# A change to a kernel

A Trainium2 kernel in Tile. Each change is traced through the code before it is run; then its result is given, and at the end why.

## The inputs

From the reference program:

~~~python
D_MODEL = 1024
BATCH = 1
SEQ = 512
DEPTH = 1
ATTN_HEADS = 8
ATTN_KV_HEADS = 2
ATTN_HEAD_DIM = 128
IDX_HEADS = 4
IDX_HEAD_DIM = 64
TOPK_MAX = 256
Q_BLOCK = 128
ROPE_THETA = 500000.0
ROPE_FRACTION = 4
SSD_EXPAND = 2
SSD_D_INNER = SSD_EXPAND * D_MODEL
SSD_HEAD_DIM = 64
SSD_HEADS = SSD_D_INNER // SSD_HEAD_DIM
SSD_GROUPS = 4
SSD_STATE = 128
SSD_CONV = 4
SSD_CHUNK = 128
SSD_CONV_CH = SSD_D_INNER + 2 * SSD_GROUPS * SSD_STATE
MEM_LEN = 256
MEM_HEADS = 4
MEM_HEAD_DIM = D_MODEL // MEM_HEADS
PEER_HEADS = 8
PEER_N_KEYS = 128
PEER_N_EXPERTS = PEER_N_KEYS * PEER_N_KEYS
PEER_KEY_DIM = 128
PEER_TOPK = 16
PEER_TOKEN_BLOCK = 128
N_BRANCHES = 2
EPS = 1e-6
IN_SPLIT_SIZES = (
    ATTN_HEADS * ATTN_HEAD_DIM,
    ATTN_KV_HEADS * ATTN_HEAD_DIM,
    ATTN_KV_HEADS * ATTN_HEAD_DIM,
    IDX_HEADS * IDX_HEAD_DIM,
    IDX_HEAD_DIM,
    IDX_HEADS,
    SSD_D_INNER,
    SSD_CONV_CH,
    SSD_HEADS,
    N_BRANCHES * D_MODEL,
)
DEPTH_2 = 2
DIFF_HEADS = 4
def setup_inputs(seed=0):
    out = dict(first_inputs(seed))
    for name, value in second_inputs(seed + 1).items():
        if name != "x":
            out[name + "_2"] = value
    for name, value in third_inputs(seed + 2).items():
        if name != "x":
            out[name + "_3"] = value
    return out
def setup_inputs(seed=0):
    import zlib
    import numpy as np
    out = dict(_drawn_inputs(seed))
    spreads = {}
    factors = {}
    for name, (base, spread) in spreads.items():
        noise = np.random.default_rng([zlib.crc32(name.encode()), seed]).standard_normal(out[name].shape)
        drawn = base * np.exp(spread * noise) if base else spread * noise
        out[name] = __import__('jax').numpy.asarray(drawn.astype(out[name].dtype))
    for name, factor in factors.items():
        out[name] = (out[name] * factor).astype(out[name].dtype)
    return out
~~~

## The kernel

This version passes the check below. Parts that the changes do not touch are left out, as marked.

~~~python
import math
from contextlib import ExitStack, contextmanager
import numpy as np
import concourse.bass as bass
import concourse.tile as tile
from concourse import mybir
F32 = mybir.dt.float32
F32R = mybir.dt.float32r
BF16 = mybir.dt.bfloat16
I32 = mybir.dt.int32
U32 = mybir.dt.uint32
AF = mybir.ActivationFunctionType
# ... lines 13 to 17 left out
T = 512
NT = 4
D = 1024
# ... lines 21 to 67 left out
def pack(I):
# ... lines 69 to 80 left out
    g["w_z"] = tpack(z, 512)
# ... lines 82 to 90 left out
    g["w_gates"] = fpack(w[:, 7012:])
    g["w_attn_branch"] = fpack(a["w_attn_branch"][0])
    ws = a["w_ssd_branch"][0].reshape(4, 512, 1024)
    g["w_ssd_branch"] = np.stack([
# ... lines 95 to 144 left out
    g["ln3"] = np.concatenate([a[f"ln{i}_{s}_3"] for i in (1, 2, 3) for s in ("g", "b")], axis=0)
    g.update(make_consts())
    return {k: np.ascontiguousarray(v) for k, v in g.items()}
class Build:
    def __init__(self, tc, A, out, ctx):
        self.tc, self.nc, self.A, self.out, self.ctx = tc, tc.nc, A, out, ctx
        p = lambda name, bufs, **k: ctx.enter_context(tc.tile_pool(name=name, bufs=bufs, **k))
# ... lines 152 to 168 left out
    def pools(self, **kw):
        with ExitStack() as st:
            ps = {}
            for name, spec in kw.items():
                bufs, side = spec if isinstance(spec, tuple) else (spec, None)
                k = {"side": side} if side else {}
                ps[name] = st.enter_context(
                    self.tc.tile_pool(name=name, bufs=bufs, reuse_waits="tile", **k))
            yield [ps[n] for n in kw] if len(ps) > 1 else ps[next(iter(kw))]
    def banks(self, **kinds):
        self.ps_open.close()
        self.kinds = kinds
        self.ps_pool = self.ps_open.enter_context(
            self.tc.tile_pool(name="ps", bufs=8, space=PSUM, reuse_waits="tile"))
    def psum(self, kind="pl"):
        return self.ps_pool.tile([128, 512], F32, name=kind, tag=kind, bufs=self.kinds[kind])
    def sm(self, n, tag, dt=F32):
        return self.small.tile([128, n], dt, name=tag, tag=tag)
    def pair(self, pool, shape, tag):
        return (pool.tile(shape, F32R, name=tag + "h", tag=tag + "h"),
                pool.tile(shape, F32R, name=tag + "l", tag=tag + "l"))
    def split(self, h, l, src):
        self.nc.scalar.activation(h, src, AF.Copy)
        self.nc.vector.tensor_sub(l, src, h.bitcast(F32))
    def wload(self, src, k, n):
        raw = self.raw.tile([128, 1024], F32, name="wr", tag="wr")
        rv = raw[:, :k * n].rearrange("p (k n) -> p k n", k=k)
        self.nc.sync.dma_start(rv, src)
        h, l = self.pair(self.wsp, [128, 1024], "w")
        self.split(h[:, :k * n], l[:, :k * n], raw[:, :k * n])
        return (h[:, :k * n].rearrange("p (k n) -> p k n", k=k),
                l[:, :k * n].rearrange("p (k n) -> p k n", k=k))
    def mm3(self, ps, a, b, start, stop):
        mm = self.nc.tensor.matmul
        mm(ps, a[0], b[0], start=start, stop=False)
        mm(ps, a[0], b[1], start=False, stop=False)
        mm(ps, a[1], b[0], start=False, stop=stop)
    def mm1(self, ps, a, b, start=True, stop=True):
        self.nc.tensor.matmul(ps, a, b, start=start, stop=stop)
    def g_lin_f(self, x, kt, wd, tiles, evac, n=512, c0=0):
        for i in tiles:
            w = self.wload(wd[i], kt, 128)
            ps = self.psum()
            m = 2 if self.fresh > 0 and n == 512 else 1
            self.fresh -= 1
            for j in range(0, n, n // m):
                c = slice(c0 + j, c0 + j + n // m)
                for k in range(kt):
                    self.mm3(ps[:, j:j + n // m], (w[0][:, k], w[1][:, k]), (x[0][:, k, c], x[1][:, k, c]),
                             k == 0, k == kt - 1)
            evac(i, ps[:, :n])
            yield
    def g_lin_t(self, x, kt, wd, blocks, nw, evac, tts=range(NT), xk=0):
        for i in blocks:
            ws = [self.wload(wd[i, j], 2, nw) for j in range(kt // 2)]
            for t in tts:
                ps = self.psum()
                for k in range(kt):
                    w = ws[k // 2]
                    c = slice(t * 128, t * 128 + 128)
                    self.mm3(ps[:, :nw], (x[0][:, xk + k, c], x[1][:, xk + k, c]),
                             (w[0][:, k % 2], w[1][:, k % 2]), k == 0, k == kt - 1)
                evac(i, t, ps[:, :nw])
                yield
    def lin_f(self, *a, **k):
        for _ in self.g_lin_f(*a, **k):
            pass
    def lin_t(self, *a, **k):
        for _ in self.g_lin_t(*a, **k):
            pass
    def weave(self, main, fill, per):
        due = 0.0
        for _ in main:
            due += per
            while due >= 1.0:
                due -= 1.0
                next(fill, None)
        for _ in fill:
            pass
# ... lines 248 to 251 left out
    def xa(self):
        return self.pair(self.xap, [128, 8, 512], "xa")
# ... lines 254 to 256 left out
    def transposes(self, srcs, rows=128):
        ps = self.psum("pt")
        for i, s in enumerate(srcs):
            self.nc.tensor.transpose(ps[:rows, i * 128:(i + 1) * 128], s, self.ident)
        return ps[:rows, :len(srcs) * 128]
# ... lines 262 to 289 left out
    def layer_norm(self, src, dst, g, b, eps=1e-5):
        nc = self.nc
        st = self.small.tile([128, 2, 6], F32, name="bn", tag="bn")
        for i in range(2):
            nc.vector.bn_stats(st[:, i], src[:, i * 512:(i + 1) * 512])
        mv = self.sm(2, "mv")
        nc.vector.bn_aggr(mv, st)
# ... lines 297 to 299 left out
    def softmax(self, p, lg, scale, normalize=True):
# ... lines 301 to 303 left out
        nc.vector.tensor_scalar(m, m, -scale, None, op0=ALU.mult)
        nc.scalar.activation(p, lg, AF.Exp, bias=m, scale=scale, accum_out=s)
# ... lines 306 to 318 left out
    def ffn(self, x, name, evac):
        nc, A = self.nc, self.A
        g, u, d = A["ffn_g" + name], A["ffn_u" + name], A["ffn_d" + name]
        with self.pools(ffp=2, fft=3) as (fp, ft):
            for lo, n in [(0, 2)] + [(j, 4) for j in range(2, 22, 4)]:
                f = self.pair(fp, [128, 4, 512], "f")
                for i in range(n):
                    sg = ft.tile([128, 512], F32, name="sg")
                    pr = ft.tile([128, 512], F32, name="pr")
                    self.lin_f(x, 8, g, [lo + i], lambda _, ps: nc.scalar.activation(sg, ps, AF.Silu))
                    self.lin_f(x, 8, u, [lo + i], lambda _, ps: nc.vector.tensor_mul(pr, sg, ps))
                    self.split(f[0][:, i], f[1][:, i], pr)
                last = lo + n == 22
                ws = [[self.wload(d[h, lo // 2 + j], 2, 512) for j in range(n // 2)] for h in range(2)]
                order = [(t, h) for h in range(2) for t in range(NT)]
                for t, h in sorted(order) if last else order:
                    ps = self.psum()
                    c = slice(t * 128, t * 128 + 128)
                    for k in range(n):
                        w = ws[h][k // 2]
                        self.mm3(ps, (f[0][:, k, c], f[1][:, k, c]), (w[0][:, k % 2], w[1][:, k % 2]),
                                 k == 0, k == n - 1)
                    evac(t, h, lo == 0, last, ps)
    def t5_tiles(self, pool):
        nc, A = self.nc, self.A
        out = []
        with self.pools(t5=2) as tp:
# ... lines 346 to 351 left out
            for h in range(4):
                ps = self.psum()
# ... lines 354 to 360 left out
                out.append(b)
# ... lines 362 to 364 left out
    def diff_mix(self, x, mix, bias, c31):
        nc, A = self.nc, self.A
        with self.pools(da=1, dw=1, dq=2, ds=6, dt=2) as (da, dw, dq, ds, dtp):
# ... lines 368 to 385 left out
            def heads(h):
                q, k = self.pair(dq, [128, 512], "dq"), self.pair(dq, [128, 512], "dk")
                qk[h] = q, k
                yield from self.g_lin_f(x, 8, w, [h], lambda _, ps: self.split(q[0], q[1], ps))
                yield from self.g_lin_f(x, 8, w, [4 + h], lambda _, ps: self.split(k[0], k[1], ps))
            def gated_conv(i):
                z = dw.tile([128, 512], F32, name="gcz")
                y = dw.tile([128, 512], F32, name="gcy")
                yield from self.g_lin_f(x, 8, w, [12 + i], lambda _, ps: nc.scalar.activation(z, ps, AF.Copy))
                yield from self.g_lin_f(x, 8, w, [16 + i], lambda _, ps: nc.vector.tensor_mul(z, z, ps))
# ... lines 396 to 399 left out
                yield from self.g_lin_f(x, 8, w, [8 + i], lambda _, ps: nc.vector.tensor_mul(y, y, ps))
                self.split(mix[0][:, 4 + i], mix[1][:, 4 + i], y)
            def attention(h):
                q, k = qk.pop(h)
                a = dq.tile([128, 4, 128], F32, name="ao")
                for qb in range(NT):
# ... lines 406 to 408 left out
                    for m in range(2):
                        r = slice(64 * m, 64 * m + 64)
                        l = self.psum("pa")
                        w1 = max(n, 256)
                        self.mm3(l[:, :w1], (q[0][r, c], q[1][r, c]), (k[0][r, :w1], k[1][r, :w1]), True, True)
# ... lines 414 to 419 left out
                        ps.append((lg, self.softmax(lg[:, :n], lg[:, :n], 1.0, normalize=False)))
                    (p0, (s0, r0)), (p1, (_, r1)) = ps
# ... lines 422 to 424 left out
                    nc.scalar.activation(pt[:, :n], self.transposes([p0[:, s * 128:s * 128 + 128] for s in range(qb + 1)]), AF.Copy)
                    o = self.psum("po")
                    for s in range(qb + 1):
                        sc, hc = slice(s * 128, s * 128 + 128), slice(h * 128, h * 128 + 128)
                        self.mm1(o[:, :128], pt[:, sc], v[:, s, hc], s == 0, s == qb)
                    nc.scalar.activation(a[:, qb], o[:, :128], AF.Copy, scale=r0)
                    yield
# ... lines 432 to 439 left out
            self.lin_t(x, 8, A["w_even_v"], [0], 512, lambda _, t, ps: nc.scalar.activation(v[:, t], ps, AF.Copy))
            for _ in heads(0):
                pass
            def fill():
                for h in range(4):
                    if h < 3:
                        yield from heads(h + 1)
                    yield from gated_conv(h)
            def main():
                for h in range(4):
                    yield from attention(h)
            self.weave(main(), fill(), 1.34)
    def second_block(self, x):
        nc, A = self.nc, self.A
# ... lines 454 to 460 left out
        for layer in range(2):
# ... lines 462 to 465 left out
            xa = self.xa()
            self.rms_f(nrm, x, gain(4 * layer), xa)
# ... lines 468 to 470 left out
            with self.pools(mixp=1) as mp:
                if layer == 0:
                    mix = self.pair(mp, [128, 8, 512], "mix")
                    self.diff_mix(xa, mix, *bias)
                    wo = A["w_out_even"]
                else:
                    mix = self.sgu_mix(xa, gp)
                    wo = A["w_out_odd"]
                with self.pools(fo=1) as fo:
                    g = gain(4 * layer + 1)
                    f = fo.tile([128, 4, D], F32, name="f")
                    def evac(i, t, ps):
                        nc.scalar.activation(f[:, t, i * 512:(i + 1) * 512], ps, AF.Copy)
# ... lines 484 to 487 left out
            xa = self.xa()
            with self.pools(accp=1) as ap:
                self.rms_f(nrm, x, gain(4 * layer + 2), xa)
                g = gain(4 * layer + 3)
                acc = ap.tile([128, 4, D], F32, name="acc")
                def evac(t, h, first, last, ps):
                    o = acc[:, t, h * 512:(h + 1) * 512]
# ... lines 495 to 498 left out
                    if last and h == 1:
                        self.post_rms(nrm, acc[:, t], g, x, t)
                self.ffn(xa, str(layer), evac)
        whole.close()
    def sgu_mix(self, x, gp):
        nc, A = self.nc, self.A
        with self.pools(sg=1, sw=2) as (sg, sw):
            u = sg.tile([128, 4, D], F32, name="u")
            v = sg.tile([128, 4, D], F32, name="v")
            vp = self.pair(sg, [128, 4, D], "vp")
# ... lines 509 to 513 left out
            wp = self.pair(sg, [128, 8, 128], "swp")
# ... lines 515 to 517 left out
            def ev(i, t, ps):
                nc.scalar.activation(v[:, t, (i - 2) * 512:(i - 1) * 512], ps, AF.Gelu)
                if i == 3:
                    self.layer_norm(v[:, t], v[:, t], lg, lb)
                    self.split(vp[0][:, t], vp[1][:, t], v[:, t])
            def eu(i, t, ps):
                nc.scalar.activation(u[:, t, i * 512:(i + 1) * 512], ps, AF.Gelu)
            self.lin_t(x, 8, A["w_odd"], [2, 3], 512, ev)
            self.lin_t(x, 8, A["w_odd"], [0, 1], 512, eu)
            mix = self.xa()
            for g in range(8):
                c = slice(g * 128, g * 128 + 128)
                ps = self.psum()
                pv = ps.rearrange("p (n c) -> p n c", n=4)
                self.mm3(pv, (wp[0][:, g], wp[1][:, g]), (vp[0][:, :, c], vp[1][:, :, c]), True, True)
# ... lines 533 to 536 left out
                for n in range(4):
                    nc.scalar.activation(h[:, n], mt[:, n], AF.Copy)
                    nc.vector.tensor_sub(l[:, n], mt[:, n], h[:, n].bitcast(F32))
        return mix
    def g_branch(self, pool, gd, wb, out, done):
        nc = self.nc
        for i in range(0, 8, 2):
            w = self.wload(wb[i // 2].rearrange("p a k n -> p (a k) n"), 8, 128)
            for j in range(2):
                s = pool.tile([128, 512], F32, name="fo")
                nc.sync.dma_start(s, gd[i + j])
                ps = self.psum()
                for k in range(4):
                    self.mm3(ps, (w[0][:, 4 * j + k], w[1][:, 4 * j + k]), (out[0][:, k], out[1][:, k]), k == 0, k == 3)
                nc.vector.tensor_mul(s, s, ps)
                done(i + j, s)
                yield
    def g_gates(self, x, pool, wd, tiles, gd):
        def ev(i, ps):
            o = pool.tile([128, 512], F32, name="fo")
            self.nc.scalar.activation(o, ps, AF.Sigmoid)
            self.nc.sync.dma_start(gd[i], o)
        yield from self.g_lin_f(x, 8, wd, tiles, ev)
    def dilated(self, x, out, gates):
        nc, A = self.nc, self.A
        sc = 128.0 ** -0.5
        with self.pools(dc=1, dq=2, dl=3) as (dc, dq, dl):
# ... lines 564 to 568 left out
            def heads(h):
                q0, k0 = self.pair(dq, [128, 512], "q0"), self.pair(dq, [128, 512], "k0")
# ... lines 571 to 573 left out
                for i, (p0, p12) in enumerate(((q0, q12), (k0, k12))):
                    yield from self.g_lin_f(x, 8, A["w_dil_qk"], [6 * h + 3 * i], lambda _, ps: self.split(p0[0], p0[1], ps))
                    for g in range(2):
                        yield from self.g_lin_f(x, 8, A["w_dil_qk"], [6 * h + 3 * i + 1 + g],
                                                lambda _, ps: nc.scalar.activation(p12[:, g], ps, AF.Copy))
                yield from self.g_lin_t(x, 8, A["w_dil_v"], [h], 384, lambda _, t, ps: nc.scalar.activation(v[:, t], ps, AF.Copy))
            def attention(h):
                q0, k0, q12, k12, v = qkv.pop(h)
                slope = 2.0 ** (-8.0 * (h + 1) / 12.0)
                for r in range(NT):
                    c = slice(r * 128, r * 128 + 128)
                    a, b = self.psum("pa"), self.psum("pa")
                    self.mm3(a, (q0[0][:, c], q0[1][:, c]), k0, True, True)
                    for g in range(2):
                        self.mm1(b[:, g * 128:g * 128 + 128], q12[:, g, c], k12[:, g, c])
# ... lines 589 to 593 left out
                    nc.scalar.activation(pt[:, :512], self.transposes([lg[:, s * 128:s * 128 + 128] for s in range(4)]), AF.Copy)
                    nc.scalar.activation(pt[:, 512:], self.transposes([lg[:, s * 128:s * 128 + 128] for s in (4, 5)]), AF.Copy)
                    o = self.psum("po")
                    for s in range(6):
                        vt = v[:, s, :128] if s < 4 else v[:, r, (s - 3) * 128:(s - 2) * 128]
                        self.mm1(o[:, :128], vt, pt[:, s * 128:s * 128 + 128], s == 0, s == 5)
                    self.split(out[0][:, h, c], out[1][:, h, c], o[:, :128])
                    yield
            for _ in heads(0):
                pass
            for h in range(4):
                self.weave(attention(h), heads(h + 1) if h < 3 else gates, 10 / 4 if h < 3 else 2)
    def mla(self, x, out, fill):
        nc, A = self.nc, self.A
        with self.pools(ma=1, mb=2) as (ma, mb), ExitStack() as st:
# ... lines 609 to 611 left out
            cf = self.pair(ma, [128, 4, 512], "cf")
            kr = ma.tile([128, 4, 32], F32, name="kr")
            ot = ma.tile([128, 4, 512], F32, name="mot")
            with self.pools(mc=1, md=2) as (mc, md):
                g = self.bcast(mc, A["mla_norm"], 512, "mlag")
                ct = mc.tile([128, 4, 544], F32, name="ct")
                def ev(i, t, ps):
                    nc.scalar.activation(ct[:, t, i * 272:(i + 1) * 272], ps, AF.Copy)
                    if i == 0:
                        return
                    y = md.tile([128, 512], F32, name="cn")
                    for b in range(2):
                        c = slice(256 * b, 256 * b + 256)
                        r = self.rstd(self.sumsq(y[:, c], ct[:, t, c]), 256, 1e-5)
                        nc.vector.scalar_tensor_tensor(y[:, c], ct[:, t, c], r, g[:, c], op0=ALU.mult, op1=ALU.mult)
                    self.to_f(y, cf, t, nk=4)
                    nc.vector.tensor_copy(kr[:, t], ct[:, t, 512:544])
                    self.rope(mb, kr[:, t:t + 1], 1, 16, cs[:, 0, t], cs[:, 1, t], "rk")
                self.lin_t(x, 8, A["w_mla_in"], [0, 1], 272, ev)
            sc = 96.0 ** -0.5
            mt, mu, mp = st.enter_context(self.pools(mt=1, mu=2, mp=4))
            def main():
                for hb in range(2):
# ... lines 635 to 637 left out
                    def evq(i, t, ps):
                        nc.scalar.activation(q[:, t], ps.rearrange("p (h e) -> p h e", h=4), AF.Copy)
                        self.rope(mb, q[:, t, :, 64:], 4, 16, cs[:, 0, t], cs[:, 1, t], "rq")
                    def evk(i, t, ps):
                        pv = ps.rearrange("p (h e) -> p h e", h=4)
                        nc.scalar.activation(k[:, t, :, :64], pv[:, :, :64], AF.Copy)
                        nc.vector.tensor_copy(k[:, t, :, 64:], kr[:, t:t + 1].to_broadcast([128, 4, 32]))
                        nc.vector.tensor_copy(v[:, t], pv[:, :, 64:])
                    self.lin_t(cf, 2, A["w_uq"], [hb], 384, evq)
                    self.lin_t(cf, 2, A["w_ukv"], [hb], 512, evk, xk=2)
                    for h in range(4):
                        qk = []
                        for nm, s in (("mqt", q), ("mkt", k)):
                            p = self.pair(mu, [96, 512], nm)
                            self.split(p[0], p[1], self.transposes([s[:, t, h] for t in range(NT)], 96))
                            qk.append(p)
                        qt, kt = qk
                        for t in range(NT):
                            c = slice(t * 128, t * 128 + 128)
                            ps = self.psum("pa")
                            self.mm3(ps, (qt[0][:, c], qt[1][:, c]), kt, True, True)
                            p = mp.tile([128, 512], F32, name="mp")
                            _, r = self.softmax(p, ps, sc, normalize=False)
                            pt = mp.tile([128, 512], F32, name="mpt")
                            nc.scalar.activation(pt, self.transposes([p[:, s * 128:s * 128 + 128] for s in range(4)]), AF.Copy)
                            o = self.psum("po")
                            for s in range(4):
                                self.mm1(o[:, :64], pt[:, s * 128:s * 128 + 128], v[:, s, h], s == 0, s == 3)
                            hh = 4 * hb + h
                            nc.vector.tensor_scalar(ot[:, t, hh * 64:hh * 64 + 64], o[:, :64], r, None, op0=ALU.mult)
                            yield
            self.weave(main(), fill, 0.5)
            for t in range(NT):
                self.to_f(ot[:, t], out, t, nk=4)
    def mem_side(self, pool, src, wk, nk, wv, nv, g=None):
        nc = self.nc
        kt = self.pair(pool, [128, nk, 256], "memk")
        v = self.pair(pool, [128, 2, 512 * nv], "memv")
        with self.pools(msa=1, msb=2) as (ma, mb):
            mf = self.pair(ma, [128, 8, 256], "memf")
# ... lines 678 to 690 left out
    def mem_attention(self, q, kt, v, out, heads, tiles, scale):
        nc = self.nc
        with self.pools(pta=2, ptb=6) as (pa, pb):
            for h in range(heads):
                pt = self.pair(pa, [128, 2, 512], "mempt")
                for t in range(NT):
                    c = slice(t * 128, t * 128 + 128)
                    ps = self.psum("pa")
                    for i in range(tiles):
                        j = h * tiles + i
                        self.mm3(ps[:, :256], (q[0][:, j, c], q[1][:, j, c]), (kt[0][:, j], kt[1][:, j]), i == 0, i == tiles - 1)
                    p = pb.tile([128, 256], F32, name="memp")
                    self.softmax(p, ps[:, :256], scale)
                    tr = self.transposes([p[:, :128], p[:, 128:]])
                    self.split(pt[0][:, :, c], pt[1][:, :, c], tr.rearrange("p (s t) -> p s t", s=2))
                    yield
                for i in range(tiles):
                    j = h * tiles + i
                    o = self.psum("po")
                    vc = slice(j * 128, j * 128 + 128)
                    for s in range(2):
                        self.mm3(o, (v[0][:, s, vc], v[1][:, s, vc]), (pt[0][:, s], pt[1][:, s]), s == 0, s == 1)
                    self.split(out[0][:, j], out[1][:, j], o)
    def third_block(self, x):
        nc, A = self.nc, self.A
        alpha = 2.0 ** 0.25
        def half_ffn(name):
            xa = self.xa()
            for t in range(NT):
                self.to_f(x[:, t], xa, t)
# ... lines 721 to 724 left out
            self.ffn(xa, name, evac)
# ... lines 726 to 729 left out
        with self.pools(gain=1) as gp:
            half_ffn("2")
            xa = self.xa()
            ln = norm(0, gp)
            for t in range(NT):
                ln(t)
                self.to_f(x[:, t], xa, t)
                nc.vector.tensor_scalar(x[:, t], x[:, t], alpha, None, op0=ALU.mult)
        gd, md = self.dtile([24, 128, T]), self.dtile([2, 8, 128, T])
        wg = A["w_gates3"]
        with self.pools(fl3=4) as fl, ExitStack() as rst:
            def keep(b):
                return lambda i, s: nc.sync.dma_start(md[b, i], s)
            with self.pools(bro=1) as bo:
                out = self.pair(bo, [128, 4, 512], "bro")
                self.dilated(xa, out, self.g_gates(xa, fl, wg, range(8, 16), gd))
                for _ in self.g_branch(fl, gd[8:16], A["w_br_dil"], out, keep(0)):
                    pass
            with self.pools(bro=1) as bo:
                out = self.pair(bo, [128, 4, 512], "bro")
                self.mla(xa, out, self.g_gates(xa, fl, wg, list(range(8)) + list(range(16, 24)), gd))
                out3 = self.pair(rst.enter_context(self.pools(fq=(1, "right"))), [128, 4, 512], "out3")
                with self.pools(mm=1) as mp:
                    kt, v = self.mem_side(mp, A["mem_3"], A["w_mem_k"], 4, A["w_mem_v"], 1)
                    q = self.pair(mp, [128, 4, 512], "memq")
                    self.lin_f(xa, 8, A["w_memq"], range(4), lambda i, ps: self.split(q[0][:, i], q[1][:, i], ps))
                    self.weave(self.mem_attention(q, kt, v, out3, 4, 1, 128.0 ** -0.5),
                               self.g_branch(fl, gd[:8], A["w_br_mla"], out, keep(1)), 0.5)
            m = self.xa()
            def last(i, s):
                for b in range(2):
                    t = fl.tile([128, 512], F32, name="fo")
# ... lines 762 to 764 left out
            for _ in self.g_branch(fl, gd[16:], A["w_br_mem"], out3, last):
                pass
# ... lines 767 to 782 left out
    def rope_tables(self, pool):
        nc, A = self.nc, self.A
# ... lines 785 to 795 left out
        for nm, quarter in (("sin", 0.0), ("cos", 0.25)):
# ... lines 797 to 813 left out
            out.append(r)
        return out
    def dsa(self, x, ad):
        nc, A = self.nc, self.A
        sc = 128.0 ** -0.5
        with self.pools(sa=1, sb=2, sd=4) as (sa, sb, sd):
# ... lines 820 to 825 left out
            def ev(i, t, ps):
                if i < 2:
                    nc.scalar.activation(qk[:, t, i * 512:(i + 1) * 512], ps, AF.Copy)
                    self.rope(sa, qk[:, t, i * 512:(i + 1) * 512].rearrange("p (h e) -> p h e", e=128), 4, 16,
                              cos[:, t, :16], sin[:, t, :16], "rq")
                    return
                nc.scalar.activation(qk[:, t, 1024:], ps[:, :256], AF.Copy)
                nc.scalar.activation(v[:, t], ps[:, 256:], AF.Copy)
                self.rope(sa, qk[:, t, 1024:].rearrange("p (h e) -> p h e", e=128), 2, 16,
                          cos[:, t, :16], sin[:, t, :16], "rk")
            def evi(i, t, ps):
                nc.scalar.activation(ix[:, t, :320], ps[:, :320], AF.Copy)
# ... lines 838 to 843 left out
            ik = self.pair(sa, [128, 512], "ikt")
# ... lines 845 to 847 left out
            for qb in range(1, NT):
                n = (qb + 1) * 128
                iq = self.pair(sb, [128, 2, 128], "iqt")
                self.split(iq[0], iq[1], self.transposes([ix[:, qb, :128], ix[:, qb, 128:256]]).rearrange("p (k t) -> p k t", k=2))
                s = sa.tile([128, n], F32, name=f"score{qb}")
                for h in range(4):
                    r = slice(64 * (h % 2), 64 * (h % 2) + 64)
                    ps = self.psum("pa")
                    self.mm3(ps[:, :n], (iq[0][r, h // 2], iq[1][r, h // 2]), (ik[0][r, :n], ik[1][r, :n]), True, True)
                    e = sd.tile([128, 512], F32, name="rel")
                    nc.scalar.activation(e[:, :n], ps[:, :n], AF.Relu, scale=0.125)
# ... lines 859 to 864 left out
                scores.append(s)
                yield
            lin = self.g_lin_t(x, 8, A["w_qkv"], [2, 0, 1], 512, ev)
            for s in scores:
                for i in range(16):
# ... lines 870 to 872 left out
                    if i % 4 == 3:
                        next(lin, None)
                        yield
                nc.vector.tensor_scalar(s, s, -1.0e38, NEG, op0=ALU.is_gt, op1=ALU.mult)
                masks.append(s)
            for _ in lin:
                pass
            kt = self.pair(sa, [128, 2, 512], "kt")
# ... lines 881 to 883 left out
            for qb in range(NT):
                n = (qb + 1) * 128
                for g in range(2):
                    qt = self.pair(sb, [128, 4, 128], "qt")
                    self.split(qt[0], qt[1],
                               self.transposes([qk[:, qb, (4 * g + j) * 128:(4 * g + j + 1) * 128] for j in range(4)])
                               .rearrange("p (k t) -> p k t", k=4))
                    o = self.psum("po")
                    vc = slice(g * 128, g * 128 + 128)
                    for j in range(4):
                        ps = self.psum("pa")
                        w1 = max(n, 256)
                        self.mm3(ps[:, :w1], (qt[0][:, j], qt[1][:, j]), (kt[0][:, g, :w1], kt[1][:, g, :w1]), True, True)
                        p = sd.tile([128, 512], F32, name="rel")
                        nc.vector.tensor_add(p[:, :n], masks[qb], ps[:, :n])
                        self.softmax(p[:, :n], p[:, :n], sc)
                        pt = sd.tile([128, 512], F32, name="spt")
                        nc.scalar.activation(pt[:, :n], self.transposes([p[:, s * 128:s * 128 + 128] for s in range(qb + 1)]), AF.Copy)
                        for s in range(qb + 1):
                            self.mm1(o[:, j * 128:j * 128 + 128], v[:, s, vc], pt[:, s * 128:s * 128 + 128], s == 0, s == qb)
                        yield
                    ao = sb.tile([128, 512], F32, name="ao")
                    nc.scalar.activation(ao, o, AF.Copy)
                    nc.sync.dma_start(ad[4 * g:4 * g + 4, :, qb * 128:n].rearrange("h p t -> p h t"),
                                      ao.rearrange("p (h t) -> p h t", h=4))
    def mix_inputs(self, x, pool, xbcd, zd):
# ... lines 910 to 921 stand in the diff
            for s in (1, 2, 3):
                nc.vector.scalar_tensor_tensor(y[:, s:], ps[:, :512 - s], cv[:, i, 3 - s:4 - s], y[:, s:],
                                               op0=ALU.mult, op1=ALU.add)
# ... lines 925 to 931 stand in the diff
        e, d, u, p = t
        nc.scalar.activation(e, x, AF.Abs)
        nc.scalar.activation(e, e, AF.Exp, scale=-1.0)
        nc.vector.tensor_scalar(d, e, 2.0, None, op0=ALU.add)
        nc.vector.reciprocal(d, d)
        nc.vector.tensor_mul(u, e, d)
        nc.vector.tensor_mul(d, u, u)
        nc.vector.tensor_scalar(p, d, 1.0 / 17.0, None, op0=ALU.mult)
        for k in (15, 13, 11, 9, 7, 5, 3):
            nc.vector.scalar_tensor_tensor(p, p, 1.0 / k, d, op0=ALU.add, op1=ALU.mult)
# ... lines 942 to 950 stand in the diff
            dsk = self.bcast(ea, A["d_skip"], 32, "dskip")
            bc4 = lambda v: v[:, None, :].to_broadcast([128, 4, 32])
            nc.vector.tensor_add(dt, dt, bc4(db))
            self.softplus(ea, dt, [128, 4, 32])
            nc.scalar.activation(al, al, AF.Exp)
            adt = ea.tile([128, 4, 32], F32, name="adt")
            nc.vector.scalar_tensor_tensor(adt, dt, -1.0, bc4(al), op0=ALU.mult, op1=ALU.mult)
            ps = self.psum("pa")
            for c in range(4):
                nc.tensor.matmul(ps[:, c * 32:c * 32 + 32], self.triu, adt[:, c], start=True, stop=True)
            acs = ea.tile([128, 4, 32], F32, name="acs")
            nc.vector.tensor_copy(acs, ps[:, :128].rearrange("p (c h) -> p c h", c=4))
            eac = ea.tile([128, 4, 32], F32, name="eac")
            nc.scalar.activation(eac, acs, AF.Exp)
            at = ea.tile([32, 512], F32, name="acst")
            nc.vector.tensor_copy(at, self.transposes([acs[:, c] for c in range(4)], 32))
            ad = self.dtile([32, 512])
# ... lines 968 to 991 stand in the diff
                nc.vector.tensor_sub(dec, acs[:, c, h8, None].to_broadcast([128, 8, 128]), ab)
                nc.scalar.activation(dec, dec, AF.Relu)
                nc.scalar.activation(dec, dec, AF.Exp, scale=-1.0)
                nc.vector.tensor_mul(dec, dec, cb[:, None, :].to_broadcast([128, 8, 128]))
                xd = eb.tile([128, 8, 64], F32, name="xdt")
                nc.vector.tensor_mul(xd, xt, hb(dt[:, c, h8]))
                y = eb.tile([128, 8, 64], F32, name="y")
                nc.gpsimd.tensor_mul(y, xt, hb(dsk[:, h8]))
                sc = cd = None
                if c < 3:
                    te = self.sm(8, "te")
                    nc.vector.tensor_sub(te, ab[:, :, 127], acs[:, c, h8])
                    nc.scalar.activation(te, te, AF.Exp)
# ... lines 1005 to 1011 stand in the diff
                    nc.scalar.activation(sc, ps.rearrange("p (h e) -> p h e", h=8), AF.Copy)
                    if c:
# ... lines 1014 to 1019 stand in the diff
                if n < 15:
                    prepare(*steps[n + 1])
                cf, z, xt, dec, xd, y, sc, cd = ready.pop((g, c))
# ... lines 1023 to 1036 stand in the diff
                    st = sc
                elif c < 3:
                    nc.gpsimd.tensor_mul(st, st, hb(cd))
                    nc.vector.tensor_add(sc, sc, st)
                    st = sc
                yv = y.rearrange("p h e -> p (h e)")
                nc.gpsimd.tensor_mul(yv, yv, z)
# ... lines 1044 to 1062 stand in the diff
    def first_mix(self):
        nc, A = self.nc, self.A
        xa = self.xa()
        with self.pools(nrm=2, ng=1) as (nrm, ng):
            g = self.bcast(ng, A["norm_mix_g"], D, "g")
            xi = ng.tile([128, 4, D], F32, name="xi")
            for t in range(NT):
                nc.sync.dma_start(xi[:, t], A["x"][t * 128:t * 128 + 128])
            self.rms_f(nrm, xi, g, xa)
        xbcd, zd, gd = self.dtile([24, 128, T]), self.dtile([4, 4, 128, 512]), self.dtile([16, 128, T])
        ad = self.dtile([8, 128, T])
        with ExitStack() as lst:
            dp, fl = lst.enter_context(self.pools(dtp=1, fl=4))
            self.dtr = dp.tile([128, 4, 32], F32, name="dtr")
# ... lines 1077 to 1083 stand in the diff
            rb = rb.tile([128, T], F32, name="rb")
            nc.sync.dma_start(rb, rd.partition_broadcast(128))
            at = self.xa()
            for k in range(8):
                r = fl.tile([128, 512], F32, name="fo")
                nc.sync.dma_start(r, ad[k])
                self.split(at[0][:, k], at[1][:, k], r)
            mp = self.pair(mpool, [128, 8, 512], "mp1")
            def ev(i, ps):
                s, u = (fl.tile([128, 512], F32, name="fo") for _ in range(2))
                nc.sync.dma_start(s, gd[8 + i])
                nc.sync.dma_start(u, gd[i])
                nc.gpsimd.tensor_mul(s, s, rb)
                nc.gpsimd.tensor_mul(s, s, acc[:, i])
                nc.vector.tensor_mul(u, u, ps)
                nc.vector.tensor_add(s, s, u)
                self.split(mp[0][:, i], mp[1][:, i], s)
            self.lin_f(at, 8, A["w_attn_branch"], range(8), ev)
            x = self.ctx.enter_context(self.pools(xp=(1, "right"))).tile([128, 4, D], F32, name="x")
            for t in range(NT):
# ... lines 1104 to 1107 left out
        return self.ctx.enter_context(self.pools(xp=1)).tile([128, 4, D], F32, name="x")
# ... lines 1109 to 1113 left out
    def cross(self, x):
        nc, A = self.nc, self.A
        with self.pools(cr=1) as cr:
            kt, v = self.mem_side(cr, A["mem"], A["w_cross_k"], 8, A["w_cross_v"], 2, A["norm_mem_g"])
            xa = self.xa()
            with self.pools(nrm=2, ng=1) as (nrm, ng):
                g = self.bcast(ng, A["norm_cross_g"], D, "g")
                self.rms_f(nrm, x, g, xa)
            q = self.pair(cr, [128, 8, 512], "cq")
            self.lin_f(xa, 8, A["w_cross_q"], range(8), lambda i, ps: self.split(q[0][:, i], q[1][:, i], ps))
            out = self.xa()
            for _ in self.mem_attention(q, kt, v, out, 4, 2, 256.0 ** -0.5):
                pass
            self.lin_t(out, 8, A["w_cross_out"], [0, 1], 512, self.residual(x))
    def peer(self, x):
        nc, A = self.nc, self.A
        n, split, kept = T - 128, 72, 20
        act = self.dtile([split - kept, 128, n])
        gd = self.dtile([n // 16, 128, 128, 16])
        xa = self.xa()
        def up(e, a):
            self.lin_f(xa, 8, A["peer_u"], [e], lambda _, ps: nc.scalar.activation(a, ps, AF.Gelu), n=n, c0=128)
        with self.pools(pr=1, gr=3) as (pr, gr):
            xr = pr.tile([128, D], F32, name="xr")
            with self.pools(nrm=2, ng=1) as (nrm, ng):
                g = self.bcast(ng, A["norm_ffn_g"], D, "g")
                self.rms_f(nrm, x, g, xa, keep={0: xr})
            sel = {k: pr.tile([128, 128], d, name=f"sel_{k}") for k, d in (("g", F32), ("e", I32), ("w", F32))}
            cache = pr.tile([128, kept, n], F32, name="cache")
            with self.pools(pk=1) as pk:
# ... lines 1144 to 1146 left out
                with self.pools(tk=2) as tk:
# ... lines 1148 to 1150 left out
                    self.peer_scores(xa, vals, idx, tk)
                with self.pools(uo=3) as uo:
                    fill = self.peer_select(vals, idx, iob, gd, sel)
                    for e in range(split):
# ... lines 1155 to 1158 left out
                        for _ in range(3):
                            next(fill, None)
                    for _ in fill:
                        pass
            sparse = self.peer_gathered(x, xr, sel, gr)
            self.banks(pl=2, pv=6)
            acc = [self.psum("pv") for _ in range(6)]
            with self.pools(vg=2, va=2, vw=3) as (vg, va, vw):
                gts, ats, ws = {}, {}, {}
                def first(e):
                    if e % 8 == 0:
                        gts[0] = vg.tile([128, n // 16, 8, 16], F32, name="gt")
                        nc.sync.dma_start(gts[0], gd[:, :, e:e + 8].rearrange("c b a t -> b c a t"))
# ... lines 1172 to 1180 left out
                    ws[e] = self.pair(vw, [128, n], "pw")
                    self.split(*ws[e], a)
                def second(i, e):
                    w = ws.pop(e)
                    v = self.wload(A["peer_v"][e][:, None, :], 1, 1024)
                    for t in range(3):
                        for h in range(2):
                            c, hc = slice(t * 128, t * 128 + 128), slice(h * 512, h * 512 + 512)
                            self.mm3(acc[2 * t + h], (w[0][:, c], w[1][:, c]), (v[0][:, 0, hc], v[1][:, 0, hc]), i == 0, i == 127)
                order = list(range(split, 128)) + list(range(split))
                for i in range(128 + 2):
# ... lines 1192 to 1195 left out
                    for _ in range(2):
                        next(sparse, None)
                for _ in sparse:
                    pass
            for t in range(3):
                for h in range(2):
                    o = x[:, t + 1, h * 512:h * 512 + 512]
                    nc.vector.tensor_add(o, o, acc[2 * t + h])
        self.banks(pl=3, pa=2, po=1, pt=2)
    def peer_gathered(self, x, xr, sel, gr, ahead=2):
        nc, A = self.nc, self.A
# ... lines 1207 to 1213 left out
        def rows(table):
            q = [row(table, k) for k in range(ahead)]
            for k in range(128):
                if k + ahead < 128:
                    q.append(row(table, k + ahead))
                yield k, q.pop(0)
        for k, r in rows(A["peer_ur"]):
            nc.vector.scalar_tensor_tensor(r, r, 1.0, xr, op0=ALU.mult, op1=ALU.mult, accum_out=w[:, k:k + 1])
            yield
        nc.scalar.activation(w, w, AF.Gelu)
        nc.vector.tensor_mul(w, w, sel["g"])
        for k, r in rows(A["peer_v"].rearrange("a b d -> (a b) d")):
            nc.vector.scalar_tensor_tensor(x[:, 0], r, w[:, k:k + 1], x[:, 0], op0=ALU.mult, op1=ALU.add)
            yield
    def peer_scores(self, x, vals, idx, pool):
        nc, A = self.nc, self.A
        for half in range(2):
            keys = pool.tile([128, 8, 128], F32, name="keys")
            nc.sync.dma_start(keys, A["keys"][half])
            for j in range(8):
                i = 8 * half + j
                q = pool.tile([128, T], F32, name="pq")
                self.lin_f(x, 8, A["w_peer_q"], [i], lambda _, ps: nc.scalar.activation(q, ps, AF.Copy))
                ps = self.psum("pa")
                for t in range(NT):
                    c = slice(t * 128, t * 128 + 128)
                    self.mm1(ps[:, c], q[:, c], keys[:, j])
                s = pool.tile([128, NT, 128], F32, name="psc")
                nc.scalar.activation(s, ps.rearrange("p (t k) -> p t k", t=NT), AF.Copy)
# ... lines 1243 to 1251 left out
    def peer_select(self, vals, idx, iob, gd, sel):
        nc = self.nc
        with self.pools(pa=1, pb=2, pg=2, oh=3) as (pa, pb, pg, po):
# ... lines 1255 to 1257 left out
            for t in (1, 2, 3, 0):
                sc = pa.tile([128, 8, 16], F32, name="sc")
                ci = pa.tile([128, 8, 16], U32, name="ci")
                for h in range(8):
# ... lines 1262 to 1265 left out
                    yield
# ... lines 1267 to 1277 left out
                for k in range(2):
# ... lines 1279 to 1283 left out
                    yield
                    e = pa.tile([128, 128], F32, name=f"e{k}")
                    for q in range(2):
# ... lines 1287 to 1291 left out
                        yield
# ... lines 1293 to 1295 left out
                        yield
                    es.append(e)
                if t == 0:
# ... lines 1299 to 1301 left out
                    continue
# ... lines 1303 to 1306 left out
                yield
                for u in range(8 * t - 8, 8 * t):
                    gs = pg.tile([128, 128, 16], F32, name="gs")
                    for v in range(0, 16, 4):
# ... lines 1311 to 1317 left out
                        ps = self.psum("pa")
                        for j in range(4):
                            self.mm1(ps[:, j * 128:j * 128 + 128], ob[:, j], oa[:, j])
                        nc.scalar.activation(gs[:, :, v:v + 4], ps.rearrange("p (t a) -> p a t", t=4), AF.Copy)
                        yield
                    nc.sync.dma_start(gd[u], gs)
    def first_block(self):
        nc, A = self.nc, self.A
# ... lines 1326 to 1328 left out
        with self.pools(nrm=2, ng=1) as (nrm, ng):
# ... lines 1330 to 1334 left out
def body(tc, A, out, stages=(1, 2, 3)):
# ... lines 1336 to 1351 left out
def kernel(**inputs):
    import concourse.bacc as _bacc
    import concourse.tile as _tile
    from concourse.bass_utils import run_bass_kernel_spmd as _run
# ... lines 1356 to 1363 left out
~~~

## The check

Each version is built for the chip and then run in the instruction-level simulator with its race detector on. The run must end, and the outputs must be finite and agree with the reference within bounds. A version can fail by a data race, a semaphore race, a deadlock, NaN or inf, wrong values, a read of memory that it has not written, or a refusal by the build. The simulator fills memory that was never written with NaN and refuses most reads of bytes that still belong to an earlier tile. Tile gives a tile its slot at its first write; tiles of one tag take their slots in the order in which the code first writes them, while other ready work may be reordered; a deadlock over slots is found when the kernel is built.

## Change 1, to the kernel above

~~~diff
--- before.py
+++ after.py
@@ -910,12 +910,6 @@
         nc, A = self.nc, self.A
         cv = pool.tile([128, 24, 5], F32, name="convw", bufs=1)
         nc.sync.dma_start(cv, A["conv"])
-        def store(f, d):
-            def ev(*a):
-                o = pool.tile([128, 512], F32, name="fo")
-                nc.scalar.activation(o, a[-1], f)
-                nc.sync.dma_start(d(*a[:-1]), o)
-            return ev
         def conv(i, ps):
             y = pool.tile([128, 512], F32, name="fo")
             nc.scalar.activation(y, ps, AF.Identity, scale=cv[:, i, 3:4], bias=cv[:, i, 4:5])
@@ -925,7 +919,13 @@
             nc.scalar.activation(y, y, AF.Silu)
             nc.sync.dma_start(xbcd[i], y)
         yield from self.g_lin_f(x, 8, A["w_xbc"], range(24), conv)
-        yield from self.g_lin_t(x, 8, A["w_z"], range(4), 512, store(AF.Silu, lambda g, t: zd[g, t]))
+        yield from self.z_block(x, pool, zd, 0)
+    def z_block(self, x, pool, zd, g):
+        def ev(g, t, ps):
+            o = pool.tile([128, 512], F32, name="fo")
+            self.nc.scalar.activation(o, ps, AF.Silu)
+            self.nc.sync.dma_start(zd[g, t], o)
+        yield from self.g_lin_t(x, 8, self.A["w_z"], [g], 512, ev)
     def softplus(self, pool, x, shape):
         nc = self.nc
         t = [pool.tile(shape, F32, name=f"sp{i}") for i in range(4)]
@@ -942,9 +942,9 @@
         nc.vector.scalar_tensor_tensor(p, p, 1.0, u, op0=ALU.add, op1=ALU.mult)
         nc.vector.tensor_scalar(e, x, 0.0, None, op0=ALU.max)
         nc.vector.scalar_tensor_tensor(x, p, 2.0, e, op0=ALU.mult, op1=ALU.add)
-    def ssd(self, acc, xbcd, zd, scale):
-        nc, A = self.nc, self.A
-        with self.pools(ea=1, eb=2) as (ea, eb):
+    def ssd(self, acc, xbcd, zd, scale, fill):
+        nc, A = self.nc, self.A
+        with self.pools(ea=1, eb=2, ey=2) as (ea, eb, ey):
             dt = self.dtr
             db = self.bcast(ea, A["dt_bias"], 32, "dtb")
             al = self.bcast(ea, A["a_log"], 32, "alog")
@@ -968,24 +968,20 @@
             nc.sync.dma_start(ad, at)
             ssq = ea.tile([128, 4, 4], F32, name="ssq")
             hb = lambda v: v[:, :, None].to_broadcast([128, 8, 64])
-            group, ready = {}, {}
+            ready = {}
             def prepare(g, c):
                 h8, cc = slice(g * 8, g * 8 + 8), slice(c * 128, c * 128 + 128)
-                if c == 0:
-                    xf = eb.tile([128, 6, 512], F32, name="xsf")
-                    for j in range(6):
-                        nc.sync.dma_start(xf[:, j], xbcd[6 * g + j])
-                    group[g] = xf
-                xf = group[g]
+                xf = eb.tile([128, 6, 128], F32, name="xsf", bufs=3)
+                nc.sync.dma_start(xf, xbcd[6 * g:6 * g + 6, :, cc].rearrange("j p t -> p j t"))
                 bf, cf = xf[:, 4], xf[:, 5]
                 z = eb.tile([128, 512], F32, name="z")
                 nc.sync.dma_start(z, zd[g, c])
                 ab = eb.tile([128, 8, 128], F32, name="acsb")
                 nc.sync.dma_start(ab, ad[h8, cc].partition_broadcast(128))
                 xt = eb.tile([128, 8, 64], F32, name="xst")
-                nc.scalar.activation(xt, self.transposes([xf[:, j, cc] for j in range(4)]).rearrange("p (h e) -> p h e", h=8), AF.Copy)
+                nc.scalar.activation(xt, self.transposes([xf[:, j] for j in range(4)]).rearrange("p (h e) -> p h e", h=8), AF.Copy)
                 ps = self.psum("pa")
-                self.mm1(ps[:, :128], bf[:, cc], cf[:, cc])
+                self.mm1(ps[:, :128], bf, cf)
                 cb = eb.tile([128, 128], F32, name="cb")
                 nc.vector.tensor_mul(cb, self.triu, ps[:, :128])
                 dec = eb.tile([128, 8, 128], F32, name="dec")
@@ -1005,7 +1001,7 @@
                     xe = ea.tile([128, 8, 64], F32, name="xe")
                     nc.gpsimd.tensor_mul(xe, xd, hb(te))
                     bt = ea.tile([128, 128], F32, name="bt")
-                    nc.scalar.activation(bt, self.transposes([bf[:, cc]]), AF.Copy)
+                    nc.scalar.activation(bt, self.transposes([bf]), AF.Copy)
                     ps = self.psum("pa")
                     self.mm1(ps, bt, xe.rearrange("p h e -> p (h e)"))
                     sc = eb.tile([128, 8, 64], F32, name="sc")
@@ -1014,6 +1010,17 @@
                         cd = self.sm(8, "cd")
                         nc.scalar.activation(cd, ab[:, :, 127], AF.Exp)
                 ready[g, c] = cf, z, xt, dec, xd, y, sc, cd
+            def branch(g, yp):
+                for i in range(0, 8, 2):
+                    w = self.wload(A["w_ssd_branch"][g, i // 2].rearrange("p a k n -> p (a k) n"), 8, 128)
+                    for j in range(2):
+                        ps = self.psum()
+                        for k in range(4):
+                            self.mm3(ps, (w[0][:, 4 * j + k], w[1][:, 4 * j + k]), (yp[0][:, k], yp[1][:, k]), k == 0, k == 3)
+                        if g == 0:
+                            nc.vector.tensor_copy(acc[:, i + j], ps)
+                        else:
+                            nc.vector.tensor_add(acc[:, i + j], acc[:, i + j], ps)
             steps = [(g, c) for g in range(4) for c in range(4)]
             prepare(0, 0)
             for n, (g, c) in enumerate(steps):
@@ -1023,14 +1030,14 @@
                 h8, cc = slice(g * 8, g * 8 + 8), slice(c * 128, c * 128 + 128)
                 if c == 0:
                     ng = self.bcast(ea, A["ssd_norm_g"][:, g * 512:(g + 1) * 512], 512, "ssdg")
-                    yp = self.pair(ea, [128, 4, 512], "yp")
+                    yp = self.pair(ey, [128, 4, 512], "yp")
                 yd = self.psum("po")
                 for h in range(8):
                     self.mm1(yd[:, h * 64:h * 64 + 64], dec[:, h], xd[:, h])
                 nc.vector.tensor_add(y, y, yd.rearrange("p (h e) -> p h e", h=8))
                 if c:
                     yo = self.psum("pa")
-                    self.mm1(yo, cf[:, cc], st.rearrange("p h e -> p (h e)"))
+                    self.mm1(yo, cf, st.rearrange("p h e -> p (h e)"))
                     nc.vector.tensor_mul(xt, yo.rearrange("p (h e) -> p h e", h=8), hb(eac[:, c, h8]))
                     nc.vector.tensor_add(y, y, xt)
                 if c == 0:
@@ -1044,19 +1051,7 @@
                 self.sumsq(ea.tile([128, 512], BF16, name="junk"), yv, ssq[:, c, g:g + 1])
                 nc.gpsimd.tensor_mul(yv, yv, ng)
                 self.to_f(yv, yp, c, nk=4)
-                yield
-                if c < 3:
-                    continue
-                for i in range(0, 8, 2):
-                    w = self.wload(A["w_ssd_branch"][g, i // 2].rearrange("p a k n -> p (a k) n"), 8, 128)
-                    for j in range(2):
-                        ps = self.psum()
-                        for k in range(4):
-                            self.mm3(ps, (w[0][:, 4 * j + k], w[1][:, 4 * j + k]), (yp[0][:, k], yp[1][:, k]), k == 0, k == 3)
-                        if g == 0:
-                            nc.vector.tensor_copy(acc[:, i + j], ps)
-                        else:
-                            nc.vector.tensor_add(acc[:, i + j], acc[:, i + j], ps)
+                fill(g, c, lambda g=g, yp=yp: branch(g, yp))
             s4 = self.sm(4, "ss4")
             nc.vector.tensor_reduce(s4, ssq, axis=AX.X, op=ALU.add)
             nc.vector.tensor_copy(scale, self.rstd(s4, 2048, 1e-6, 4))
@@ -1077,7 +1072,21 @@
             rs = dp.tile([128, 4], F32, name="rs")
             self.weave(self.dsa(xa, ad), self.mix_inputs(xa, fl, xbcd, zd), 40 / 46)
             acc = lst.enter_context(self.pools(acc1=1)).tile([128, 8, 512], F32, name="acc1")
-            self.weave(self.ssd(acc, xbcd, zd, rs), self.g_gates(xa, fl, A["w_gates"], range(16), gd), 1.0)
+            gates = self.g_gates(xa, fl, A["w_gates"], range(16), gd)
+            late = []
+            def fill(g, c, branch):
+                if c == 0 and late:
+                    late.pop()()
+                if c == 3:
+                    late.append(branch)
+                    if g == 3:
+                        late.pop()()
+                if g < 3 and c == (0 if g == 0 else 3):
+                    for _ in self.z_block(xa, fl, zd, g + 1):
+                        pass
+                if c in (1, 2):
+                    next(gates, None), next(gates, None)
+            self.ssd(acc, xbcd, zd, rs, fill)
             rd = self.dtile([T])
             nc.sync.dma_start(rd.rearrange("(c p) -> p c", p=128), rs)
             rb, mpool = lst.enter_context(self.pools(g2=1, mp1=1))
~~~

### Trace

1. The diff, hunk by hunk.
- `mix_inputs`: `store` goes; the z projection becomes `self.z_block(x, pool, zd, 0)`, so only `zd[0, t]` is written there. The new `z_block` writes `zd[g, t]` for one g through tag `fo`.
- `ssd`: it takes `fill`, and gains a pool `ey` with two buffers.
- `prepare`: `xsf` shrinks from [128,6,512] per group to [128,6,128] per chunk with bufs=3, and is loaded by one DMA. The `cc` indices on `bf`, `cf` and the transposes go.
- `branch(g, yp)`: the branch product, moved out of the loop body; it touches `pl` banks, the `wload` tags and `acc`.
- Step loop: `yp` comes from `ey`; `cf` loses `cc`; the `yield` and the inline product become `fill(g, c, ...)`.
- `first_mix`: the weave goes; a `fill` decides when `late` branches, `z_block` and `gates` are issued.

2. Does the new `xsf` load carry the right data? `xbcd` is [24,128,512]. `xbcd[6 * g:6 * g + 6, :, cc].rearrange("j p t -> p j t")` gives [128,6,128], equal to the tile, with the partition in dim 0 on the SBUF side and a contiguous 512-byte last dim. For g=3 the rows are 18 to 23, within 24. Then `bf = xf[:, 4]` and `cf = xf[:, 5]` are [128,128], what `self.mm1(ps[:, :128], bf, cf)` needs, and `xf[:, j]` is a 128 by 128 transpose source. The state product takes `cf` as [128,128] against 512 columns. Shapes agree.

3. Are three `xsf` slots enough? Step n calls `prepare(*steps[n + 1])` and then pops its own entry, so chunks n and n+1 are alive. The tile for n+1 is the second live one; the tile for n+3 can take the slot of n, whose last reader, for c > 0 the `cf` matmul of step n, is issued by step n. No cycle.

4. Space. `xsf` was 2 x 12288 = 24576 bytes and is 3 x 3072 = 9216, a saving of 15360. `yp` was 2 x 8192 = 16384 and is 32768, a growth of 16384. The net is +1024 bytes per partition. The total cannot be formed from the printed lines, since the sizes of other live pools are left out.

5. Is `yp` alive when a delayed branch reads it? Group 0: at (0,3) `late` receives the branch with yp0. At (1,0) `yp` for group 1 is written by `to_f` into the second slot, then `late.pop()()` issues branch 0. Group 2's first `yp` write at (2,0) needs yp0's slot, whose readers were issued at (1,0). At (2,0) branch 1 pops, at (3,0) branch 2, and at (3,3) branch 3 is appended and popped by `if g == 3`. Each branch runs once and in order, so `if g == 0` initialises `acc` before any add. The default arguments `g=g, yp=yp` bind the right group.

6. PSUM and gates. `branch` and `z_block` take `pl` banks one at a time, each started by `k == 0` and evacuated at once. `next(gates, None)` runs twice at c=1 and c=2 in four groups, so 16 times. `g_lin_f` calls `evac` before each yield, so all 16 tiles of `range(16)` are written to `gd` before the later `lin_f` reads them. `tensor_copy` and `tensor_add` from PSUM have one PSUM input each. The engines suit the memories.

7. Who writes `zd[g, c]`, and when does `prepare` read it? The reader is `nc.sync.dma_start(z, zd[g, c])` inside `prepare`. The writers are now `mix_inputs` for g=0, and in `fill`:
`if g < 3 and c == (0 if g == 0 else 3):` then `z_block(xa, fl, zd, g + 1)`.
By hand:
- before `ssd`: `zd[0, 0..3]` written.
- n=0, (0,0): prepare(0,1) reads `zd[0,1]`; at the end `fill(0,0)` writes `zd[1, 0..3]`.
- n=3, (0,3): prepare(1,0) reads `zd[1,0]`, already written. `fill(0,3)` issues no z block, as c must be 0 for g=0.
- n=4 to 6: prepare(1,1) to prepare(1,3) read `zd[1]`, written. `fill(1,0)` to `fill(1,2)` issue no z block.
- n=7, (1,3): the loop body begins with `if n < 15: prepare(*steps[n + 1])`, which is prepare(2,0), reading `zd[2,0]`. Nothing has written `zd[2]`. Only at the end of that same body does `fill(1,3)` run z_block(2).

8. Could anything turn the order round? `ready.pop((g, c))` and the whole compute body stand between the read and `fill`, and `fill` is the last call of the body. Tile tracks dependences from the order in which the code issues accesses. With the read issued first and the write second, it orders the write after the read, so the schedule keeps the fault instead of hiding it. Where `dtile` gets its memory is left out, but `zd` is a fresh tile of this function and the old writer of `zd[2]` and `zd[3]` was removed. The same occurs at n=11: prepare(3,0) reads `zd[3,0]` before `fill(2,3)`. Later chunks of those groups read after the write, since prepare(2,1) runs at n=8.

9. What follows from the bad read? The DRAM bytes of `zd[2,0]` hold the simulator's NaN fill. If no check stopped the run at that read, the DMA would bring them into `z`, and at step (2,0) `nc.gpsimd.tensor_mul(yv, yv, z)` would make the whole gated output of that chunk NaN. `sumsq` would then put NaN into `ssq[:, 0, 2]`, `to_f` would carry it into `yp`, and `branch` into `acc`. It would reach the first block's `x` and thus the output. No race results, because the read and the later write are ordered; no deadlock results, because the order is acyclic.

10. Weighing. The slot, shape, bank and gate checks close; space is near unchanged. The z-block timing does not close: `zd[2,0]` and `zd[3,0]` are read before being written, on every schedule. The cause is a read of never-written DRAM; since the fill is NaN, the symptom expected first is NaN met on the way, with a direct report of the unwritten read as the nearest alternative.

Verdict before the run: it produces NaN or inf (chance of passing: 3 in 100).

### Result

The version produced NaN or inf.

~~~text
NonfiniteError: scratch2_181 has 65536 nan elements, 100%
~~~

## Trying a fix

Steps 7 and 8 found this. The 65536 NaN elements, 100%, equal the 128 x 512 read of `zd[2, 0]`; `scratch2_181` is likely `zd`. The z block must be issued before step (g, 3); c = 2 suffices for groups 2 and 3.

~~~diff
--- before.py
+++ after.py
@@ -1082,5 +1082,5 @@
                     if g == 3:
                         late.pop()()
-                if g < 3 and c == (0 if g == 0 else 3):
+                if g < 3 and c == (0 if g == 0 else 2):
                     for _ in self.z_block(xa, fl, zd, g + 1):
                         pass
~~~

`zd[2]` is now written at the end of (1,2) and `zd[3]` at the end of (2,2), each one step before `prepare` reads chunk 0; `zd[1]` is still written at (0,0). No tile is added. The remaining risk is what the NaN hid: 1024 more bytes per partition were already accepted by the build, and the slot orders close, so numerical bounds are the main unknown. Chance of passing: 93 in 100.

The patched version passed the check.

The pass confirms, in the simulator, that writing `zd[2]` and `zd[3]` one step earlier removes the NaN, and that the values stay within bounds; the patched version was not run on a chip. The patch cures the fault, adds no tile and keeps the z blocks of groups 1 to 3 inside `ssd`. That `scratch2_181` is `zd` rests on the left-out `dtile`, as the try's "likely" allows. Testing `c == 0` for each `g < 3` would also place the writes early enough.

## Why change 1 failed

The code decides it: a read of DRAM must be issued after the write that fills it, since Tile orders accesses as the code issues them. `prepare` runs one step ahead, so the block of the next group has to be issued by the end of the step before the last chunk.

Before the change, `mix_inputs` wrote all of `range(4)`, and `weave` drained it before `ssd` began.

A chip would be harmed: it would gate two chunks with whatever bytes lay in that DRAM, by the code's order alone (not run).

The trace in hindsight. Step 7 decided it, by running n=7 by hand and finding `prepare(2,0)` ahead of `fill(1,3)`; step 8 rightly adds that Tile keeps the issued order. The counts of steps 4 and 6 hold: 24576 to 9216 for `xsf`, 16384 to 32768 for `yp`, net +1024 bytes, and 16 gate tiles. Step 10's preference for NaN over an unwritten-read report was a forecast that the message bears out in kind. The pass of the patched version settles the remaining doubts on space and on the `yp` and `xsf` slots, for the build and the simulator.

To carry over. When a producer is moved from before a loop into it, and the loop prefetches ahead, list for each group the step that issues the write and the step that issues the first prefetch, including the group boundary.
